# A change to a kernel

A Trainium2 kernel in Tile. Each change is traced through the code before it is run; then its result is given, and at the end why.

## The inputs

From the reference program:

~~~python
D_MODEL = 1024
BATCH = 1
SEQ = 512
DEPTH = 2
CHUNK = 64
D_MIX = D_MODEL
D_ATTN = D_MIX // 2
D_RG = D_MIX // 4
D_S5 = D_MIX - D_ATTN - D_RG
ATTN_HEAD_DIM = 64
ATTN_HEADS = D_ATTN // ATTN_HEAD_DIM
N_PREV_CHUNKS = 8
BAND = (N_PREV_CHUNKS + 1) * CHUNK
REL_CLIP = 128
RG_CONV_WIDTH = 4
RG_BLOCKS = 4
RG_BLOCK_DIM = D_RG // RG_BLOCKS
RG_C = 8.0
S5_GROUP_DIM = 16
S5_GROUPS = D_S5 // S5_GROUP_DIM
S5_STATE = 64
D_IN = 3 * D_ATTN + 2 * D_RG + D_S5
FFN_DIM = 2816
N_EXPERTS = 8
TOP_K = 2
EXPERT_DIM = 2816
EXPERT_BLOCK = 128
N_DENSE = (DEPTH + 1) // 2
N_MOE = DEPTH // 2
EPS = 1e-6
kernel_name = "hybrid_chunk_attn_rglru_s5_moe"
_first_inputs = setup_inputs
_narrow_inputs = setup_inputs
~~~

The reference program's inputs, by name, type and shape:

~~~text
x: float32 [1, 512, 1024]
norm_mix_g: float32 [2, 1024]
w_in: float32 [2, 1024, 2304]
attn_rel_bias: float32 [2, 8, 257]
rg_conv_w: float32 [2, 4, 256]
rg_conv_b: float32 [2, 256]
rg_wx: float32 [2, 4, 64, 64]
rg_bx: float32 [2, 256]
rg_wa: float32 [2, 4, 64, 64]
rg_ba: float32 [2, 256]
rg_lambda: float32 [2, 256]
s5_a_re: float32 [2, 16, 64]
s5_a_im: float32 [2, 16, 64]
s5_log_dt: float32 [2, 16]
s5_b_re: float32 [2, 16, 64, 16]
s5_b_im: float32 [2, 16, 64, 16]
s5_c_re: float32 [2, 16, 16, 64]
s5_c_im: float32 [2, 16, 16, 64]
s5_d: float32 [2, 256]
s5_w_glu: float32 [2, 256, 256]
g_group: float32 [2, 1024]
w_out: float32 [2, 1024, 1024]
norm_ffn_g: float32 [2, 1024]
ffn_w1: float32 [1, 1024, 2816]
ffn_w3: float32 [1, 1024, 2816]
ffn_w2: float32 [1, 2816, 1024]
moe_router: float32 [1, 1024, 8]
moe_w1: float32 [1, 8, 1024, 2816]
moe_w3: float32 [1, 8, 1024, 2816]
moe_w2: float32 [1, 8, 2816, 1024]
final_norm_g: float32 [1024]
~~~

## The kernel

This version passes the check below. Parts that the changes do not touch are left out, as marked.

~~~python
import math
from contextlib import ExitStack
import numpy as np
import concourse.bass as bass
import concourse.tile as tile
from concourse import mybir
from concourse.bass import ds
from concourse._compat import with_exitstack
F32 = mybir.dt.float32
F16 = mybir.dt.float16
I32 = mybir.dt.int32
U32 = mybir.dt.uint32
AF = mybir.ActivationFunctionType
OP = mybir.AluOpType
SP = mybir.EngineType.SP
S = 512
D = 1024
NB = S // 128
KD = D // 128
H = 8
FF = 2816
NF = FF // 128
NE = 8
NG = 16
WS = 1024.0
AS = 16.0
GS = 4.0
OUT_S = 1.0 / (WS * AS)
EPS = 1e-6
CAPS = [256, 240, 192, 176, 144, 128, 112, 80]
PAIRS = [(0, 7), (1, 6), (2, 5), (3, 4)]
BASE = [sum(CAPS[:i]) for i in range(NE)]
OVB = sum(CAPS)
def _max_overflow_blocks():
    best = {(0, S): 0}
    state = {(0, 2 * S, S): 0}
    for r in range(NE):
        nxt = {}
        for (_, left, top), nb in state.items():
            for blocks in range(0, (S + 127) // 128 + 1):
                c_min = 0 if blocks == 0 else CAPS[r] + 128 * (blocks - 1) + 1
                if c_min > min(left, top):
                    break
                key = (r + 1, left - c_min, top)
                nxt[key] = max(nxt.get(key, -1), nb + blocks)
        state = nxt
    return max(state.values())
AHEAD = 5
RAW_BUFS = 3
WS_BUFS = 7
T4_BUFS = 26
T2_BUFS = 12
MAXOV = _max_overflow_blocks()
ROWS = OVB + 128 * MAXOV
class Ctx:
    pass
@with_exitstack
def tile_trunk(ctx: ExitStack, tc: tile.TileContext, a: dict, out: bass.AP, dbg=None, upto=99):
    nc = tc.nc
    dbg = dbg or {}
    V, A, P, T, SY = nc.vector, nc.scalar, nc.gpsimd, nc.tensor, nc.sync
    cpool = ctx.enter_context(tc.tile_pool(name="cpool", bufs=1))
    t4p = ctx.enter_context(tc.tile_pool(name="t4p", bufs=T4_BUFS))
    t2p = ctx.enter_context(tc.tile_pool(name="t2p", bufs=T2_BUFS))
    smp = ctx.enter_context(tc.tile_pool(name="smp", bufs=4))
    rawp = ctx.enter_context(tc.tile_pool(name="rawp", bufs=RAW_BUFS))
    wsp = ctx.enter_context(tc.tile_pool(name="wsp", bufs=WS_BUFS))
    psp = ctx.enter_context(tc.tile_pool(name="psp", bufs=8, space=bass.MemoryType.PSUM))
    drp = ctx.enter_context(tc.tile_pool(name="drp", bufs=1, space=bass.MemoryType.DRAM))
    ctx.enter_context(tc.manual_schedule())
    def t4(shape, dt=F32, name="t"):
        return t4p.tile(shape, dt, tag="t4", name=name)
    def t2(shape, dt=F32, name="s"):
        return t2p.tile(shape, dt, tag="t2", name=name)
    def bank(shape=None, name="ps"):
        return psp.tile(shape or [128, 512], F32, tag="b", name=name)
    def sm(cols, dt=F32, name="sm", bufs=4, tag=None):
        return smp.tile([128, cols], dt, tag=tag or f"sm{name}{cols}", name=name, bufs=bufs)
    def dump(name, ap):
        if name in dbg:
            P.dma_start(dbg[name], ap)
    xt = [cpool.tile([128, D], F32, name=f"x{b}") for b in range(NB)]
    cst = cpool.tile([128, a["cst"].shape[1]], F32, name="cst")
    ident = cst[:, 0:128]
    triu = cst[:, 128:256]
    iota = cst[:, 256:512]
    ones = cst[:, 512:640]
    caps_r = cst[:, 640:648]
    base_r = cst[:, 648:656]
    s5p = cpool.tile([128, 3, 16], F32, name="s5p")
    rgp = cpool.tile([128, 2, 2, 8], F32, name="rgp")
    gcol = cpool.tile([128, 2, 2, 2], F32, name="gcol")
    pcn = cpool.tile([128, 3, 16], F32, name="pcn")
    for i, v in enumerate((-0.5, math.e, -1.0)):
        P.memset(pcn[:, i], v)
    gb = {}
    def load_gain(key, ap, q=A):
        gb[key] = t4([128, D], name=f"g{key}")
        q.dma_start(gb[key], bass.AP(tensor=ap.tensor, offset=ap.offset, ap=[[0, 128], [1, D]]))
    A.dma_start(s5p, a["s5p"])
    SY.dma_start(xt[0], a["x"][0:128, :])
    load_gain(("mix", 0), a["norm_mix_g"][0], SY)
    SY.dma_start(cst[:, 0:128], a["cst"][:, 0:128])
    SY.dma_start(xt[1], a["x"][128:256, :])
    def late_loads():
        A.dma_start(rgp, a["rgp"])
        A.dma_start(gcol, a["gcol"])
        A.dma_start(cst[:, 128:], a["cst"][:, 128:])
    chunks = []
    units = []
    W = Ctx()
    W.n_dma = W.n_split = W.pos = 0
    W.raw, W.left, W.done = {}, {}, {}
    def w_add(src, n, to=None):
        c = len(chunks)
        chunks.append((src, n))
        for o in range(0, n, 1024):
            units.append((c, o, min(1024, n - o), to))
    def w_pump(most=1 << 30):
        while W.n_dma < min(most, len(chunks)) and len(W.left) < RAW_BUFS:
            src, n = chunks[W.n_dma]
            t = rawp.tile([128, 2048], F32, tag="raw", name="raw")
            SY.dma_start(t[:, :n], src() if callable(src) else src)
            W.raw[W.n_dma] = t
            W.left[W.n_dma] = (n + 1023) // 1024
            W.n_dma += 1
    def w_split(dst=None):
        c, o, n, _ = units[W.n_split]
        r = W.raw[c][:, o:o + n]
        if dst is None:
            h = wsp.tile([128, 1024], F16, tag="wh", name="wh")
            lo = wsp.tile([128, 1024], F16, tag="wl", name="wl")
            W.done[W.n_split] = (h, lo)
            h, lo = h[:, :n], lo[:, :n]
        else:
            h, lo = dst
        A.activation(h, r, AF.Copy, scale=WS)
        V.scalar_tensor_tensor(lo, r, WS, h, op0=OP.mult, op1=OP.subtract)
        W.n_split += 1
        W.left[c] -= 1
        if W.left[c] == 0:
            del W.left[c], W.raw[c]
            w_pump()
    def w_ahead(n):
        while W.n_split < min(W.pos + n, len(units)) and units[W.n_split][3] is None:
            w_split()
    def w_get(ahead=AHEAD):
        w_ahead(ahead)
        r = W.done.pop(W.pos)
        W.pos += 1
        return r
    def w_to(dst):
        assert W.n_split == W.pos and units[W.n_split][3] is not None
        w_split(dst)
        W.pos += 1
    for l in range(2):
        for c in range(9):
            w_add(a["win"][l, c], 2048)
        for c in range(4):
            w_add(a["wout"][l, c], 2048, to="wo")
        if l == 0:
            for f in range(NF):
                w_add(a["fw13"][f], 2048)
            for c in range(KD):
                w_add(a["fw2"][c, :, 0:2048], 2048)
                w_add(a["fw2"][c, :, 2048:2816], 768)
    w_pump(1)
    for b in (2, 3):
        SY.dma_start(xt[b], a["x"][b * 128:(b + 1) * 128, :])
    w_pump()
    def rsqrt_col(ss, n, inv, tagn):
        v = sm(n, name="rv")
        P.tensor_scalar(v, ss, inv, EPS, op0=OP.mult, op1=OP.add)
        y = sm(n, name=f"rw{tagn}")
        P.tensor_tensor(y, v, pcn[:, 0, 0:n], op=OP.pow)
        return y
    def mul(o, x, y, e=None):
        (e or V).tensor_tensor(o, x, y, op=OP.mult)
    def add(o, x, y, e=None):
        (e or V).tensor_tensor(o, x, y, op=OP.add)
    def sub(o, x, y, e=None):
        (e or V).tensor_tensor(o, x, y, op=OP.subtract)
    tcount = [0]
    def tv(n, dt=F32):
        tcount[0] += 1
        return smp.tile([128, n], dt, tag=f"tv{n}_{dt}", name=f"tv{tcount[0]}", bufs=18)
    RND = 12582912.0
    def fma(o, x, c, y, n):
        t = tv(n)
        P.tensor_scalar(t, x, c, None, op0=OP.mult)
        add(o, t, y, P)
    def horner(x, coef, last, n):
        y = tv(n)
        P.tensor_scalar(y, x, coef[0], coef[1], op0=OP.mult, op1=OP.add)
        for c in coef[2:]:
            mul(y, y, x, P)
            P.tensor_scalar(y, y, c, None, op0=OP.add)
        if last is not None:
            mul(y, y, last, P)
        return y
    def vexp(o, x, n):
        P.tensor_tensor(o, pcn[:, 1, 0:n], x, op=OP.pow)
    def vrcp(o, x, n):
        P.tensor_tensor(o, x, pcn[:, 2, 0:n], op=OP.pow)
    def vround(k):
        P.tensor_scalar(k, k, RND, None, op0=OP.add)
        P.tensor_scalar(k, k, RND, None, op0=OP.subtract)
    def vsincos(so, co, y, n):
# ... lines 209 to 218 left out
        cf = ((0.0, -1 / 3628800.), (1 / 362880., 1 / 40320.), (-1 / 5040., -1 / 720.), (1 / 120., 1 / 24.),
              (-1 / 6., -0.5), (1.0, 1.0))
        sc = sm(2 * n, name="sc", bufs=1).rearrange("p (i n) -> p i n", i=2)
        cc = sm(2 * n, name="cc", bufs=1).rearrange("p (i n) -> p i n", i=2)
        for i in range(2):
            P.memset(sc[:, i], cf[0][i])
# ... lines 225 to 248 left out
    NP = 16
    are, aim, ldt = s5p[:, 0], s5p[:, 1], s5p[:, 2]
    pc = cpool.tile([128, 16, NP], F32, name="pc")
    dt_, ex, sn, cs, a_re, a_im, f_re, f_im, r8, c8, s8 = (pc[:, i] for i in range(11))
    sp4 = cpool.tile([128, 2, 2, 2], F32, name="sp4")
    rgh = cpool.tile([128, 2, 2, 2], F32, name="rgh")
# ... lines 255 to 277 left out
    def small_params2():
# ... lines 279 to 282 left out
        for i in range(3):
            c_, s_ = (c8, s8) if i == 2 else (tv(NP), tv(NP))
            t1 = tv(NP)
            mul(t1, s, s, P)
# ... lines 287 to 290 left out
    def rg_params():
# ... lines 292 to 294 left out
        P.tensor_scalar(lv.rearrange("p (l h) -> p l h", l=2), lam, -1.0, None, op0=OP.mult)
        P.tensor_scalar(z, lv, 0.0, None, op0=OP.max)
        P.tensor_scalar(ng, lv, 0.0, None, op0=OP.min)
        sub(ng, ng, z, P)
        vexp(z, ng, n)
# ... lines 300 to 304 left out
        p = horner(q2, [1 / 17., 1 / 15., 1 / 13., 1 / 11., 1 / 9., 1 / 7., 0.2, 1 / 3., 1.0], q, n)
        P.tensor_scalar(lv, lv, 0.0, None, op0=OP.max)
        fma(p, p, 2.0, lv, n)
        pv = p.rearrange("p (l h) -> p l h", l=2)
# ... lines 309 to 311 left out
    def cmul(o_re, o_im, x_re, x_im, y_re, y_im, tmp, e):
        t1, t2 = tmp
        mul(t1, x_re, y_re, e)
        mul(t2, x_im, y_im, e)
        sub(o_re, t1, t2, e)
        mul(t1, x_re, y_im, e)
        mul(t2, x_im, y_re, e)
        add(o_im, t1, t2, e)
    def s5_prep(l):
        Z = Ctx()
        j = slice(8 * l, 8 * l + 8)
        e = P
        def a0(e=P):
# ... lines 325 to 344 left out
            Z.nci = Z.bb[:, 2]
        big = lambda t: t.unsqueeze(2).to_broadcast([128, 8, 8, 16])
        pwb = lambda i, o: Z.pw[:, i, o:o + 8].rearrange("p k j -> p j k").unsqueeze(3).to_broadcast([128, 8, 8, 16])
        def a1(e=V):
            Z.wb = [t4([128, 8, 8, 16], name=f"wb{i}") for i in range(2)]
            tm = [t4([128, 8, 8, 16], name=f"wbt{i}") for i in range(2)]
            cmul(Z.wb[0], Z.wb[1], big(Z.bb[:, 0]), big(Z.bb[:, 1]), pwb(0, 0), pwb(1, 0), tm, e)
        def a2(e=P):
            Z.ca = [t4([128, 8, 8, 16], name=f"ca{i}") for i in range(2)]
            t1, t2_ = [t4([128, 8, 8, 16], name=f"cat{i}") for i in range(2)]
            cr, ci = Z.bc[:, :, 2], Z.nci
            mul(t1, big(cr), pwb(0, 1), e)
            mul(t2_, big(ci), pwb(1, 1), e)
            add(Z.ca[0], t1, t2_, e)
            mul(t1, big(ci), pwb(0, 1), e)
            mul(t2_, big(cr), pwb(1, 1), e)
            sub(Z.ca[1], t1, t2_, e)
        def a3(e=P):
# ... lines 363 to 365 left out
            E = Z.E
# ... lines 367 to 386 left out
        def a4():
            Z.wbT = [t4([128, 8, 128], name=f"wbT{i}") for i in range(2)]
            for i in range(2):
                for h in range(2):
                    ps = bank([128, 4, 128])
                    for q in range(4):
                        T.transpose(ps[:, q], Z.wb[i][:, 4 * h + q].rearrange("p s c -> p (s c)"), ident)
                    A.activation(Z.wbT[i][:, 4 * h:4 * h + 4], ps, AF.Copy)
            Z.wb = None
        def a5():
            Z.K = [t4([16, 8, 8, 16], name=f"K{i}") for i in range(2)]
            for q in range(2):
# ... lines 399 to 406 left out
                for par in range(2):
                    A.activation(Z.K[par][:, 4 * q:4 * q + 4], pss[par], AF.Copy)
            dd = t2([16, NG, 16], name="dd")
            A.dma_start(dd, a["s5d"][:, l])
# ... lines 411 to 414 left out
        def a6():
            Z.wt = [t4([128, 8, 128], name=f"wt{i}") for i in range(2)]
            for i in range(2):
                P.memset(Z.wt[i], 0.0)
        def a7():
            for i in range(2):
                for k in range(8):
                    A.dma_start(Z.wt[i][16 * k:16 * k + 16, :, 16 * (7 - k):128],
                                Z.K[i][:, :, 0:k + 1].rearrange("p g l c -> p g (l c)"))
            Z.K = None
        Z.steps = [a0, a1, a2, a3, a4, a5, a6, a7]
        return Z
    def mm3(ps, wh, wl, xh, xl, start, stop):
        T.matmul(ps, wh, xh, start=start, stop=False)
        T.matmul(ps, wh, xl, start=False, stop=False)
        T.matmul(ps, wl, xh, start=False, stop=stop)
    def mm3t(ps, xh, xl, wh, wl, start, stop):
        T.matmul(ps, xh, wh, start=start, stop=False)
        T.matmul(ps, xh, wl, start=False, stop=False)
        T.matmul(ps, xl, wh, start=False, stop=stop)
    def split_ps(h, lo, ps, scale):
        A.activation(h, ps, AF.Copy, scale=scale)
        V.scalar_tensor_tensor(lo, ps, scale, h, op0=OP.mult, op1=OP.subtract)
    def norm1(b, g):
        ss = sm(1, name="ss")
        u = t4([128, D], name="u")
        A.activation(u, xt[b], AF.Square, accum_out=ss)
        r = rsqrt_col(ss, 1, 1.0 / D, "n")
        V.scalar_tensor_tensor(u, xt[b], r, g, op0=OP.mult, op1=OP.mult)
        return u
    def norm2(b, u, uh, ul):
        for hf in range(2):
            ps = bank([128, 4, 128])
            for q in range(4):
                T.transpose(ps[:, q], u[:, (4 * hf + q) * 128:(4 * hf + q + 1) * 128], ident)
            split_ps(uh[hf][:, :, b * 128:(b + 1) * 128], ul[hf][:, :, b * 128:(b + 1) * 128], ps, AS)
    def alloc_u(name):
        return [t4([128, 4, 512], F16, name=f"{name}{i}") for i in range(2)]
    def mixer(l, Z, side, n1, n2):
        st = Ctx()
        uh, ul = alloc_u("uh"), alloc_u("ul")
        us_d = drp.tile([256, 8, 64], F32, name=f"usd{l}")
        ys_d = drp.tile([256, 8, 64], F32, name=f"ysd{l}")
        def load_small():
            st.rgw = t2([128, 2, 2, 128], name="rgw")
            A.dma_start(st.rgw, a["rgw"][l])
            st.wg = t2([128, 2, 256], name="wg")
            A.dma_start(st.wg, a["wglu"][l])
            st.ga = t2([128, 512], name="ga_")
            g = a["g_group"][l]
            A.dma_start(st.ga, bass.AP(tensor=g.tensor, offset=g.offset, ap=[[0, 128], [1, 512]]))
        def proj_v(b, ws):
            ps = bank()
            m = slice(b * 128, b * 128 + 128)
            for c, (wh, wl) in enumerate(ws):
                for k in range(KD):
                    w = slice(k * 128, k * 128 + 128)
                    mm3t(ps[:, c * 128:(c + 1) * 128], uh[k // 4][:, k % 4, m], ul[k // 4][:, k % 4, m], wh[:, w], wl[:, w],
                         k == 0, k == KD - 1)
            A.activation(st.v[b // 2][:, b % 2], ps, AF.Copy, scale=OUT_S)
        def proj(out, scale=OUT_S, rr=None):
            wh, wl = w_get()
            ps = bank()
            for k in range(KD):
                w = slice(k * 128, k * 128 + 128)
                mm3(ps, wh[:, w], wl[:, w], uh[k // 4][:, k % 4], ul[k // 4][:, k % 4], k == 0, k == KD - 1)
            A.activation(out, rr(ps) if rr else ps, AF.Copy, scale=scale)
        def rg_conv(i):
            if i == 0:
                st.xc = t4([128, 2, 512], name="xc")
            w = rgp[:, l, i]
            o = st.xc[:, i]
            x0 = st.xr[:, i]
            V.tensor_scalar(o, x0, w[:, 3:4], w[:, 4:5], op0=OP.mult, op1=OP.add)
            for k in (2, 1, 0):
                d = 3 - k
                V.scalar_tensor_tensor(o[:, d:512], x0[:, 0:512 - d], w[:, k:k + 1], o[:, d:512], op0=OP.mult, op1=OP.add)
        def rg_gates(gi):
            t = t4([128, 2, 512], name="tg")
            if gi:
                st.ta = t
            else:
                st.tx = t
            for i in range(2):
                ps = bank()
                T.matmul(ps, st.rgw[:, gi, i], st.xc[:, i], start=True, stop=True)
                A.activation(t[:, i], ps, AF.Tanh, scale=0.5, bias=rgh[:, l, i, gi:gi + 1])
        def rg_a():
            st.a = t4([128, 2, 512], name="ga")
            for i in range(2):
                A.activation(st.a[:, i], st.ta[:, i], AF.Exp, scale=sp4[:, l, i, 1:2], bias=sp4[:, l, i, 1:2])
            for i in range(2):
                A.activation(st.ta[:, i], st.ta[:, i], AF.Tanh, scale=sp4[:, l, i, 0:1], bias=sp4[:, l, i, 0:1])
            V.scalar_tensor_tensor(st.tx, st.tx, 1.0, st.xc, op0=OP.add, op1=OP.mult)
            mul(st.xc, st.a, st.a, P)
        def rg_b():
            V.scalar_tensor_tensor(st.ta, st.xc, 1.0, st.ta, op0=OP.add, op1=OP.mult)
            A.activation(st.ta, st.ta, AF.Sqrt)
            A.activation(st.gate, st.gate, AF.Gelu_apprx_tanh)
        def rg_scan():
            V.scalar_tensor_tensor(st.tx, st.tx, 0.5, st.ta, op0=OP.mult, op1=OP.mult)
            for i in range(2):
                V.tensor_tensor_scan(st.xc[:, i], st.a[:, i], st.tx[:, i], 0.0, op0=OP.mult, op1=OP.add)
            mul(st.gate, st.xc, st.gate, P)
            st.tx = st.a = st.ta = st.xc = None
        def fnorm(y, gi, k0, half):
            F = Ctx()
            def f1():
                F.sq = t4([128, 2, 512], name="sq")
                A.activation(F.sq, y(), AF.Square)
            def f2():
                ps = bank([128, 512])
                for b in range(NB):
                    for i in range(2):
                        T.matmul(ps[:, b:b + 1], F.sq[:, i, b * 128:(b + 1) * 128], ones[:, 0:1], start=(i == 0), stop=(i == 1))
                ss = sm(4, name="fss")
                V.tensor_copy(ss, ps[:, 0:4])
                r = rsqrt_col(ss, 4, half * half / 256.0, "f")
                F.r2 = sm(4, name="fr2")
                V.tensor_scalar(F.r2, r, half * AS, None, op0=OP.mult)
            def f3():
                pr = bank([128, 512])
                for b in range(NB):
                    T.matmul(pr[:, b * 128:(b + 1) * 128], F.r2[:, b:b + 1].to_broadcast([128, 128]), ident, start=True, stop=True)
                for i in range(2):
                    V.scalar_tensor_tensor(F.sq[:, i], y()[:, i], gcol[:, l, gi, i:i + 1], pr, op0=OP.mult, op1=OP.mult)
                A.activation(st.mh[1][:, k0:k0 + 2], F.sq, AF.Copy)
                sub(st.ml[1][:, k0:k0 + 2], F.sq, st.mh[1][:, k0:k0 + 2])
            return f1, f2, f3
        def s5_out():
            A.dma_start(us_d.rearrange("(h p) s c -> p h s c", h=2), st.us)
        def s5_in():
            st.U = t4([128, NG, 64], name="U")
            src = us_d.rearrange("(g ch) s c -> s ch g c", ch=16)
            for k in range(8):
                A.dma_start(st.U[16 * k:16 * k + 16], src[7 - k])
# ... lines 551 to 567 left out
        def s5_scan():
            rr = Z.R.rearrange("p j c -> p (j c)")
            tm = st.dm
            for i in range(2):
                V.tensor_tensor_scan(tm[i][:, 1].rearrange("p j c -> p (j c)"), rr,
                                     tm[i][:, 0].rearrange("p j c -> p (j c)"), 0.0, op0=OP.mult, op1=OP.add)
            st.sp = t4([128, 2, 8, 64], name="s5p_")
            P.memset(st.sp[:, :, :, 0:1], 0.0)
            er, ei = Z.E[:, 0, :, 0:63], Z.E[:, 1, :, 0:63]
            sr, si = tm[0][:, 1, :, 0:63], tm[1][:, 1, :, 0:63]
            cmul(st.sp[:, 0, :, 1:64], st.sp[:, 1, :, 1:64], sr, si, er, ei, (tm[0][:, 0, :, 0:63], tm[1][:, 0, :, 0:63]), P)
            st.dm = None
# ... lines 580 to 592 left out
        def s5_back1():
            dst = ys_d.rearrange("(g ch) s c -> s ch g c", ch=16)
            for s in range(8):
                A.dma_start(dst[s], st.ys[16 * s:16 * s + 16])
        def s5_back2():
            st.yT = t4([128, 2, 512], name="yT")
            A.dma_start(st.yT, ys_d.rearrange("(h p) s c -> p h (s c)", h=2))
        def s5_glu():
            st.y2 = t4([128, 2, 512], name="y2")
            for i in range(2):
                ps = bank()
                for k in range(2):
                    T.matmul(ps, st.wg[:, k, i * 128:(i + 1) * 128], st.yT[:, k], start=(k == 0), stop=(k == 1))
                tg = t2([128, 512], name="tg")
                A.activation(tg, ps, AF.Tanh, scale=0.5)
                yv = st.y2[:, i].rearrange("p (c s) -> p s c", s=8)
                V.scalar_tensor_tensor(yv, tg.rearrange("p (s c) -> p s c", s=8), 1.0,
                                       st.yT[:, i].rearrange("p (s c) -> p s c", s=8), op0=OP.add, op1=OP.mult)
            st.yT = None
        AT, bias, osb = {}, {}, {}
        def load_bias(hp):
            t = t4([128, 2, 512], name="bias")
            A.dma_start(t, a["bias"][l, hp])
            P.memset(t[0:64, :, 448:512], -1e30)
            bias[hp] = t
        def att_s(u):
            hp, qb = divmod(u, 4)
            n = 128 * (qb + 1)
            mx, nm, sl = sm(2, name="mx"), sm(2, name="nm"), sm(2, name="sl", bufs=8)
            sc = t4([128, 2, 512], name="sc")
            for s in range(2):
# ... lines 624 to 626 left out
                V.tensor_tensor_reduce(sc[:, s, :n], ps[:, :n], bias[hp][:, s, 512 - n:512], 1.0, -3.0e38,
                                       op0=OP.add, op1=OP.max, accum_out=mx[:, s:s + 1])
            V.tensor_scalar(nm, mx, -1.0, None, op0=OP.mult)
            for s in range(2):
                A.activation(sc[:, s, :n], sc[:, s, :n], AF.Exp, bias=nm[:, s:s + 1], accum_out=sl[:, s:s + 1])
            AT[u] = (sc, sl)
        def att_t(u):
# ... lines 634 to 637 left out
            for s in range(2):
# ... lines 639 to 641 left out
                if s == 0:
                    A.activation(pT[:, s, :n], ps[:, :n], AF.Copy)
                else:
                    V.tensor_copy(pT[:, s, :n], ps[:, :n])
            V.reciprocal(sl, sl)
            AT[u] = (pT, sl)
        def att_pv(u):
            hp, qb = divmod(u, 4)
            pT, sl = AT.pop(u)
            if hp == 0:
                osb[qb] = t2([128, 512], name="osb")
# ... lines 653 to 658 left out
            mul(osb[qb][:, hp * 128:(hp + 1) * 128].rearrange("p (s d) -> p s d", s=2), po,
                sl.unsqueeze(2).to_broadcast([128, 2, 64]))
        def att_o1(qb):
            ss = sm(1, name="ss")
            o = t2([128, 512], name="o")
            A.activation(o, osb[qb], AF.Square, accum_out=ss)
            r = rsqrt_col(ss, 1, 1.0 / 512, "n")
            V.scalar_tensor_tensor(o, osb[qb], r, st.ga, op0=OP.mult, op1=OP.mult)
            osb[qb] = o
        def att_o2(qb):
            if qb == 0:
                st.mh[0] = t4([128, 4, 512], F16, name="mh0")
                st.ml[0] = t4([128, 4, 512], F16, name="ml0")
            ps = bank([128, 4, 128])
            o = osb.pop(qb)
            for q in range(4):
                T.transpose(ps[:, q], o[:, q * 128:(q + 1) * 128], ident)
            split_ps(st.mh[0][:, :, qb * 128:(qb + 1) * 128], st.ml[0][:, :, qb * 128:(qb + 1) * 128], ps, AS)
        wo = []
        def load_wo():
            t = t4([128, 2, D], F16, name="wo")
            w_to((t[:, 0], t[:, 1]))
            wo.append(t)
        def w_out(b, hf):
            ps = bank()
            c = slice(hf * 512, hf * 512 + 512)
            m = slice(b * 128, b * 128 + 128)
            for k in range(KD):
                kk = (k + 4) % 8
                mm3t(ps, st.mh[kk // 4][:, kk % 4, m], st.ml[kk // 4][:, kk % 4, m], wo[kk][:, 0, c], wo[kk][:, 1, c],
                     k == 0, k == KD - 1)
            V.scalar_tensor_tensor(xt[b][:, c], ps, OUT_S, xt[b][:, c], op0=OP.mult, op1=OP.add)
        def run(key):
            for f in side.pop(key, []):
                f()
        st.v = [t4([128, 2, 512], name=f"v{i}") for i in range(2)]
        g = gb["mix", l]
        u = {0: norm1(0, g)}
        w_ahead(4)
        u[1] = norm1(1, g)
        norm2(0, u.pop(0), uh, ul)
        ws = [w_get(4 - c) for c in range(4)]
        run("start")
        load_small()
        for b in range(NB):
            if b + 2 < NB:
                u[b + 2] = norm1(b + 2, g)
            if b + 1 < NB:
                norm2(b + 1, u.pop(b + 1), uh, ul)
            if b == NB - 1:
                w_ahead(2)
            proj_v(b, ws)
            run(("v", b))
        ws = None
        st.us = t4([128, 2, 8, 64], name="us")
        for i in range(2):
            proj(st.us[:, i].rearrange("p s c -> p c s"), rr=lambda ps: ps.rearrange("p (c s) -> p c s", s=8))
        run("us")
        st.xr = t4([128, 2, 512], name="xr")
        proj(st.xr[:, 0])
        s5_out()
        proj(st.xr[:, 1])
        run("xr")
        st.gate = t4([128, 2, 512], name="gate")
        rg_conv(0)
        proj(st.gate[:, 0])
        rg_conv(1)
        st.xr = None
        s5_in()
        proj(st.gate[:, 1])
        run("gate")
        rg_gates(1)
        st.q, st.k = [None, None], [None, None]
        def qk(i, isk):
            o = st.k if isk else st.q
            if i % 2 == 0:
                o[i // 2] = t4([128, 2, 512], name="k" if isk else "q")
            proj(o[i // 2][:, i % 2], OUT_S if isk else OUT_S * 0.125)
        qk(0, 0)
        rg_gates(0)
        load_bias(0)
        qk(0, 1)
        run("k0")
        rg_a()
        st.mh = [None, t4([128, 4, 512], F16, name="mh1")]
        st.ml = [None, t4([128, 4, 512], F16, name="ml1")]
        f1, f2, f3 = fnorm(lambda: st.gate, 0, 0, 1.0)
        e1, e2, e3 = fnorm(lambda: st.y2, 1, 2, 0.5)
        q = lambda i: qk(i, 0)
        k = lambda i: qk(i, 1)
        pre = {0: [lambda: q(1), rg_b], 1: [lambda: k(1), rg_scan], 4: [lambda: q(2)], 5: [lambda: k(2)],
               8: [lambda: q(3)], 9: [lambda: k(3)]}
        post = {1: [s5_state], 2: [f1, s5_scan], 3: [f2], 4: [f3, s5_y], 5: [s5_back1],
                6: [s5_back2], 8: [s5_glu], 9: [e1], 10: [e2], 11: [e3, load_wo, load_wo],
                12: [load_wo, load_wo, lambda: att_o1(0)],
                13: [load_wo, load_wo, lambda: att_o1(1), lambda: att_o2(0)],
                14: [load_wo, load_wo, lambda: att_o1(2), lambda: w_out(0, 0)],
                15: [lambda: att_o1(3), lambda: att_o2(1), lambda: w_out(0, 1), lambda: att_o2(2), lambda: w_out(1, 0), lambda: att_o2(3)]}
        if l == 0:
            late = {2: [s5_state], 3: [f1, s5_scan], 4: [f2], 5: [f3, s5_y], 6: [s5_back1], 7: [s5_back2],
                    9: [s5_glu], 10: [e1], 11: [e2, load_wo, load_wo]}
            post[1] = []
            post.update(late)
            post[12] = [e3] + post[12]
            post[8] = []
        att_s(0)
        att_s(1)
        for u_ in range(16):
            if u_ + 2 < 16:
                att_s(u_ + 2)
            if u_ == 0:
                att_t(0)
            for f in pre.get(u_, []):
                f()
            if u_ + 1 < 16:
                att_t(u_ + 1)
            att_pv(u_)
            for f in post.get(u_, []):
                f()
            run(u_)
            if u_ in (0, 4, 8):
                load_bias(u_ // 4 + 1)
        u[0] = n1(0)
        w_out(1, 1)
        n2(0, u.pop(0))
        w_out(2, 0)
        u[1] = n1(1)
        w_out(2, 1)
        n2(1, u.pop(1))
        w_out(3, 0)
        u[2] = n1(2)
        w_ahead(AHEAD)
        w_out(3, 1)
        n2(2, u.pop(2))
        u[3] = n1(3)
        return u
    hh = {}
    def make_norm(key, l, tok=None):
        def n1(b):
            u = norm1(b, gb[key, l])
            if tok is not None:
                t = t4([128, 2, D], F16, name="tok")
                tok.append(t)
                A.activation(t[:, 0], u, AF.Copy, scale=AS)
                V.scalar_tensor_tensor(t[:, 1], u, AS, t[:, 0], op0=OP.mult, op1=OP.subtract)
            return u
        def n2(b, u):
            if b == 0:
                hh["h"], hh["l"] = alloc_u("fh"), alloc_u("fl")
            norm2(b, u, hh["h"], hh["l"])
        return n1, n2
    Z0 = s5_prep(0)
    n1, n2 = make_norm("ffn", 0)
    z = Z0.steps
    side = {"start": [late_loads], ("v", 1): [small_params, z[0], z[3], z[2], rg_params], "xr": [z[1]], "k0": [z[4]],
            0: [z[5], z[6]], 1: [z[7]], 9: [lambda: load_gain(("ffn", 0), a["norm_ffn_g"][0])]}
    u = mixer(0, Z0, side, n1, n2)
    Z0 = None
    for b in range(NB):
        dump(f"xm0_{b}", xt[b])
    if upto < 1:
        return
    y_d = drp.tile([ROWS, D], F32, name="y_d")
    zt = t4([128, D], name="zt")
    P.memset(zt, 0.0)
    for i in range(MAXOV):
        P.dma_start(y_d[OVB + 128 * i:OVB + 128 * i + 128], zt)
    Z1 = s5_prep(1)
    z1 = dict(zip((2, 3, 5, 7, 11, 13, 15, 17), Z1.steps))
    def ffn_dense():
        gh, gl = [], []
        def evac(f, pp):
            if f % 4 == 0:
                gh.append(t4([128, 4, 512], F16, name="gh"))
                gl.append(t4([128, 4, 512], F16, name="gl"))
            sl = t2([128, 512], name="slu")
            A.activation(sl, pp[0], AF.Silu, scale=OUT_S)
            V.scalar_tensor_tensor(sl, pp[1], OUT_S * GS, sl, op0=OP.mult, op1=OP.mult)
            A.activation(gh[-1][:, f % 4], sl, AF.Copy)
            sub(gl[-1][:, f % 4], sl, gh[-1][:, f % 4])
        def half(ps, ws, c):
            wh, wl = ws
            for k in range(KD):
                w = slice(k * 128, k * 128 + 128)
                mm3(ps[:, c], wh[:, w], wl[:, w], hh["h"][k // 4][:, k % 4, c], hh["l"][k // 4][:, k % 4, c], k == 0, k == KD - 1)
        lo, hi, al = slice(0, 384), slice(384, 512), slice(0, 512)
        for f in range(NF):
            pp = [bank(), bank()]
            if f == 0:
                ws = [w_get(), w_get()]
                for m in range(2):
                    half(pp[m], ws[m], lo)
                n2(3, u.pop(3))
                for m in range(2):
                    half(pp[m], ws[m], hi)
            else:
                for m in range(2):
                    half(pp[m], w_get(), al)
            evac(f, pp)
            if f in z1:
                z1[f]()
        hh["h"] = hh["l"] = None
        sc = 1.0 / (GS * WS)
        for dt in range(KD):
            ws = [w_get(AHEAD if dt < 6 else 3) for _ in range(3)]
            ps = bank([128, NB, 128])
            for b in range(NB):
                m = slice(b * 128, b * 128 + 128)
                for f in range(NF):
                    wh, wl = ws[f // 8]
                    c = slice((f % 8) * 128, (f % 8) * 128 + 128)
                    mm3t(ps[:, b], gh[f // 4][:, f % 4, m], gl[f // 4][:, f % 4, m], wh[:, c], wl[:, c], f == 0, f == NF - 1)
            c = slice(dt * 128, dt * 128 + 128)
            for b in range(NB):
                V.scalar_tensor_tensor(xt[b][:, c], ps[:, b], sc, xt[b][:, c], op0=OP.mult, op1=OP.add)
            if dt == 4:
                load_gain(("mix", 1), a["norm_mix_g"][1])
    ffn_dense()
    for b in range(NB):
# ... lines 878 to 880 left out
    tok = []
    n1, n2 = make_norm("ffn", 1, tok)
    side = {9: [lambda: load_gain(("ffn", 1), a["norm_ffn_g"][1])]}
    u = mixer(1, Z1, side, n1, n2)
    Z1 = None
    n2(3, u.pop(3))
    for b in range(NB):
        dump(f"xm1_{b}", xt[b])
    if upto < 3:
        return
    rt = cpool.tile([128, KD, NE], F32, name="rt")
    P.dma_start(rt, a["router"])
    rth = cpool.tile([128, 2, KD, NE], F16, name="rth")
    A.activation(rth[:, 0], rt, AF.Copy, scale=WS)
    V.scalar_tensor_tensor(rth[:, 1], rt, WS, rth[:, 0], op0=OP.mult, op1=OP.subtract)
    tri16 = cpool.tile([128, 2, 128], F16, name="tri16")
    V.tensor_copy(tri16[:, 0], triu)
    V.tensor_copy(tri16[:, 1], ones)
    def rtile(name, shape, dt=F32):
        return cpool.tile([128] + shape, dt, name=name)
# ... lines 901 to 911 left out
    for b in range(NB):
        V.max(mx[:, b], lg[:, b])
        V.max_index(ix[:, b], mx[:, b], lg[:, b])
    ixf = rtile("ixf", [2, NB])
# ... lines 916 to 924 left out
    for k in range(2):
        V.tensor_tensor(oh[:, k], i8.unsqueeze(1).to_broadcast([128, NB, NE]),
                        ixf[:, k].unsqueeze(2).to_broadcast([128, NB, NE]), op=OP.is_equal)
    m16 = rtile("m16", [NB, NE], F16)
    add(m16, oh[:, 0], oh[:, 1])
    psr = bank([128, NB + 1, NE])
# ... lines 931 to 934 left out
    for b in range(NB):
        T.matmul(psr[:, NB], tri16[:, 1], m16[:, b], start=(b == 0), stop=(b == NB - 1))
    pos = rtile("pos", [NB + 1, NE])
    V.tensor_copy(pos, psr)
    cnt = pos[:, NB]
    cso = rtile("cso", [8])
    cix = rtile("cix", [8], U32)
    V.max(cso, cnt)
    V.max_index(cix, cso, cnt)
    _, es = nc.values_load_multi_w_load_instructions(cix.bitcast(I32)[0:1, 0:NE], engines=[SP], min_val=0, max_val=NE - 1)
    def ld13(r, f):
        w_add(lambda: a["mw13"][ds(es[r], 1), f].rearrange("a p c -> p (a c)"), 2048)
    def ld2(r, c):
        for o, n in ((0, 2048), (2048, 768)):
            w_add(lambda o=o, n=n: a["mw2"][ds(es[r], 1), c, :, o:o + n].rearrange("a p c -> p (a c)"), n)
    for pair in PAIRS:
        for f in range(NF):
# ... lines 952 to 975 left out
    sub(dl, dl, tq)
    bc = lambda t: t.unsqueeze(1).to_broadcast([128, NB, NE])
    sl = rtile("sl", [NB, NE])
    V.tensor_tensor(sl, pos[:, 0:NB], bc(ecap), op=OP.is_ge)
    mul(sl, sl, bc(dl))
    add(sl, sl, pos[:, 0:NB])
    add(sl, sl, bc(ebase))
    slot = rtile("slot", [2, NB])
    for k in range(2):
        mul(oh[:, k], oh[:, k], sl)
    V.tensor_reduce(slot, oh, axis=mybir.AxisListType.X, op=OP.add)
# ... lines 987 to 991 left out
    ib = iota[:, 0:MAXOV].unsqueeze(2).to_broadcast([128, MAXOV, NE])
    bo = lambda t: t.unsqueeze(1).to_broadcast([128, MAXOV, NE])
    V.tensor_tensor(ob[:, 0], ib, bo(ost), op=OP.is_ge)
    V.tensor_tensor(ob[:, 1], ib, bo(cum), op=OP.is_lt)
# ... lines 996 to 1002 left out
    class Expert:
        def __init__(self, N, rows):
            self.N, self.rows = N, rows
            self.nblk = (N + 127) // 128
            self.small = N <= 128
        def hilo(self, name, tiles):
            r = []
            for i in range(tiles):
                if self.small:
                    t = t4([128, 2, 8, 128], F16, name=name)
                    r.append((t[:, 0, :, :self.N], t[:, 1, :, :self.N]))
                else:
                    r.append(tuple(t4([128, 8, 256], F16, name=name)[:, :, :self.N] for _ in range(2)))
            return r
        def onehot(self, rel):
            N = self.N
            self.ohs = t2([128, NB, 256], F16, name="ohs")
            tmp = t2([128, NB, 256], F16, name="oht")
            for b in range(NB):
                V.tensor_scalar(tmp[:, b, :N], iota[:, :N], rel[:, 0, b:b + 1], None, op0=OP.is_equal)
                V.scalar_tensor_tensor(self.ohs[:, b, :N], iota[:, :N], rel[:, 1, b:b + 1], tmp[:, b, :N],
                                       op0=OP.is_equal, op1=OP.add)
        def gather(self, d):
            N = self.N
            if d == 0:
                self.xg = self.hilo("xg", 1)[0]
            ps = bank([128, 2, 256])
            for i in range(2):
                for b in range(NB):
                    T.matmul(ps[:, i, :N], tok[b][:, i, d * 128:(d + 1) * 128], self.ohs[:, b, :N], start=(b == 0), stop=(b == NB - 1))
            A.activation(self.xg[0][:, d], ps[:, 0, :N], AF.Copy)
            V.tensor_copy(self.xg[1][:, d], ps[:, 1, :N])
            if d == KD - 1:
                self.ohs = None
        def up(self, f, get):
            N = self.N
# ... lines 1039 to 1043 left out
            for m in range(2):
                wh, wl = get()
                for k in range(KD):
                    w = slice(k * 128, k * 128 + 128)
                    mm3(ps[:, m, :N], wh[:, w], wl[:, w], self.xg[0][:, k], self.xg[1][:, k], k == 0, k == KD - 1)
            sg = t2([128, 2, 256], name="sg")
            gh, gl = self.g[f // 8]
            A.activation(sg[:, 0, :N], ps[:, 0, :N], AF.Silu, scale=OUT_S)
            V.scalar_tensor_tensor(sg[:, 1, :N], ps[:, 1, :N], OUT_S * GS, sg[:, 0, :N], op0=OP.mult, op1=OP.mult)
            A.activation(gh[:, f % 8], sg[:, 1, :N], AF.Copy)
            sub(gl[:, f % 8], sg[:, 1, :N], gh[:, f % 8])
            if f == NF - 1:
                self.xg = None
        def down(self, dt, get):
            N = self.N
            ps = bank()
            for f in range(NF):
                if f % 8 == 0:
                    wh, wl = get()
                c = slice((f % 8) * 128, (f % 8) * 128 + 128)
                gh, gl = self.g[f // 8]
                mm3(ps[:, :N], wh[:, c], wl[:, c], gh[:, f % 8], gl[:, f % 8], f == 0, f == NF - 1)
            self.yt = t2([128, 256], name="yt")
            A.activation(self.yt[:, :N], ps[:, :N], AF.Copy, scale=1.0 / (GS * WS))
            if dt == KD - 1:
                self.g = None
        def back(self, dt):
# ... lines 1071 to 1074 left out
            for i in range(self.nblk):
                n = min(128, self.N - 128 * i)
                T.transpose(self.pst[i][:n, (dt % 4) * 128:(dt % 4) * 128 + 128], self.yt[:, i * 128:i * 128 + n], ident)
                if dt % 4 == 3:
# ... lines 1079 to 1083 left out
    def rel_slots(off):
        rel = sm(2 * NB, name="rel").rearrange("p (k b) -> p k b", k=2)
        if isinstance(off, float):
            V.tensor_scalar(rel, slot, -off, None, op0=OP.add)
        else:
            V.tensor_scalar(rel, slot, off, None, op0=OP.subtract)
        return rel
    ex = [Expert(CAPS[r], lambda i, n, r=r: y_d[BASE[r] + 128 * i:BASE[r] + 128 * i + n]) for r in range(NE)]
    def prep(pair, d):
        for r in pair:
            if d == 0:
                ex[r].onehot(rel_slots(float(BASE[r])))
            ex[r].gather(d)
    for d in range(KD):
        prep(PAIRS[0], d)
    for p, pair in enumerate(PAIRS):
        for f in range(NF):
            for r in pair:
                ex[r].up(f, w_get)
        last = None
        for dt in range(KD):
            for r in pair:
                ex[r].down(dt, w_get)
                if last is not None:
                    ex[last[0]].back(last[1])
                last = (r, dt)
            if p + 1 < len(PAIRS):
                prep(PAIRS[p + 1], dt)
        ex[last[0]].back(last[1])
    nov = nc.values_load(obe[0:1, MAXOV:MAXOV + 1], min_val=0, max_val=MAXOV)
    with tc.For_i(0, nov, 1) as it:
        e = nc.values_load(obe[0:1, ds(it, 1)], engines=[SP], min_val=0, max_val=NE - 1)
        x = Expert(128, lambda i, n: y_d[ds(it * 128 + OVB, 128)])
        x.onehot(rel_slots(ctr))
        for d in range(KD):
            x.gather(d)
        jobs = [(lambda f=f: a["mw13"][ds(e, 1), f], 2048) for f in range(NF)]
        for c in range(KD):
            jobs += [(lambda c=c: a["mw2"][ds(e, 1), c, :, 0:2048], 2048), (lambda c=c: a["mw2"][ds(e, 1), c, :, 2048:2816], 768)]
        todo = []
        def get():
            if not todo:
                src, n = jobs.pop(0)
                r = rawp.tile([128, 2048], F32, tag="raw", name="raw")
                SY.dma_start(r[:, :n], src().rearrange("a p c -> p (a c)"))
                for o in range(0, n, 1024):
                    m = min(1024, n - o)
                    h = wsp.tile([128, 1024], F16, tag="wh", name="wh")
                    lo = wsp.tile([128, 1024], F16, tag="wl", name="wl")
                    A.activation(h[:, :m], r[:, o:o + m], AF.Copy, scale=WS)
                    V.scalar_tensor_tensor(lo[:, :m], r[:, o:o + m], WS, h[:, :m], op0=OP.mult, op1=OP.subtract)
                    todo.append((h, lo))
            return todo.pop(0)
        for f in range(NF):
            x.up(f, get)
        for dt in range(KD):
            x.down(dt, get)
            x.back(dt)
        V.tensor_scalar(ctr, ctr, 128.0, None, op0=OP.add)
    load_gain("fin", a["final_norm_g"])
    for b in range(NB):
        for k in range(2):
            yg = t4([128, D], name="yg")
            P.indirect_dma_start(out=yg, out_offset=None, in_=y_d[:, :],
                                 in_offset=bass.IndirectOffsetOnAxis(ap=sloti[:, k, b:b + 1], axis=0))
            V.scalar_tensor_tensor(xt[b], yg, gt[:, k, b:b + 1], xt[b], op0=OP.mult, op1=OP.add)
        dump(f"xf1_{b}", xt[b])
        ss = sm(1, name="ss")
        o = t4([128, D], name="of")
        A.activation(o, xt[b], AF.Square, accum_out=ss)
        r = rsqrt_col(ss, 1, 1.0 / D, "n")
        V.scalar_tensor_tensor(o, xt[b], r, gb["fin"], op0=OP.mult, op1=OP.mult)
        SY.dma_start(out[b * 128:(b + 1) * 128], o)
def _skew_index():
    i = np.arange(128)[:, None]
    j = np.arange(512)[None, :]
    return np.clip(i + 384 - j, -128, 128) + 128
def pack(inputs):
    f = {k: np.asarray(v) for k, v in inputs.items()}
    c = np.ascontiguousarray
    o = {}
    o["x"] = c(f["x"].reshape(S, D))
    w = f["w_in"]
    qk = [w[:, :, o + 128 * i:o + 128 * i + 128] for i in range(4) for o in (0, 512)]
    w = np.concatenate([w[:, :, 1024:1536], w[:, :, 2048:2304], w[:, :, 1536:2048]] + qk, axis=2)
    o["win"] = c(w.reshape(2, 8, 128, 9, 2, 128).transpose(0, 3, 2, 4, 1, 5)).reshape(2, 9, 128, 2048)
    o["wout"] = c(f["w_out"].reshape(2, 4, 2, 128, 1024).transpose(0, 1, 3, 2, 4)).reshape(2, 4, 128, 2048)
    def w13(w1, w3):
        n = w1.shape[0]
        t = np.stack([w1.reshape(n, 8, 128, NF, 128), w3.reshape(n, 8, 128, NF, 128)], axis=1)
        return c(t.transpose(0, 4, 3, 1, 2, 5)).reshape(n, NF, 128, 2048)
    def w2(w_):
        n = w_.shape[0]
        return c(w_.reshape(n, NF, 128, 8, 128).transpose(0, 3, 2, 1, 4)).reshape(n, 8, 128, FF)
# ... lines 1178 to 1181 left out
    o["router"] = c(f["moe_router"][0].reshape(8, 128, 8).transpose(1, 0, 2))
    for k in ("norm_mix_g", "norm_ffn_g", "g_group", "final_norm_g"):
        o[k] = c(f[k])
    o["gcol"] = c(f["g_group"][:, 512:].reshape(2, 2, 2, 128).transpose(3, 0, 1, 2))
    bias = f["attn_rel_bias"][:, :, _skew_index()]
    o["bias"] = c(bias.reshape(2, 4, 2, 128, 512).transpose(0, 1, 3, 2, 4))
    hp = lambda t: t.reshape(2, 2, 128).transpose(2, 0, 1)
    cw = f["rg_conv_w"].reshape(2, 4, 2, 128).transpose(3, 0, 2, 1)
    o["rgp"] = c(np.concatenate([cw] + [hp(f[k])[..., None] for k in ("rg_conv_b", "rg_bx", "rg_ba", "rg_lambda")], axis=3))
# ... lines 1191 to 1197 left out
    o["s5p"] = c(sp.reshape(3, 2, 8, 2, 64).transpose(3, 4, 0, 1, 2)).reshape(128, 3, 16)
    cr = lambda t: t.transpose(0, 1, 3, 2)
    bc = np.stack([f["s5_b_re"], f["s5_b_im"], cr(f["s5_c_re"]), cr(f["s5_c_im"])])
    o["s5bc"] = c(bc.reshape(4, 2, 8, 2, 64, 16).transpose(1, 3, 4, 2, 0, 5)).reshape(2, 128, 8, 4, 16)
# ... lines 1202 to 1212 left out
def kernel(**inputs):
    import concourse.bacc as _bacc
    from concourse.bass_utils import run_bass_kernel_spmd as _run
    arrays = pack(inputs)
    nc = _bacc.Bacc("TRN2", target_bir_lowering=False, num_devices=1)
    aps = {k: nc.dram_tensor(k, v.shape, mybir.dt.from_np(v.dtype), kind="ExternalInput").ap() for k, v in arrays.items()}
    out = nc.dram_tensor("out", (S, D), F32, kind="ExternalOutput").ap()
    with tile.TileContext(nc) as tc:
        tile_trunk(tc, aps, out)
    r = _run(nc, [arrays], core_ids=[0])
    return r.results[0]["out"].reshape(1, S, D)
~~~

## The check

Each version is built for the chip and then run in the instruction-level simulator with its race detector on. The run must end, and the outputs must be finite and agree with the reference within bounds. A version can fail by a data race, a semaphore race, a deadlock, NaN or inf, wrong values, a read of memory that it has not written, or a refusal by the build. The simulator fills memory that was never written with NaN and refuses most reads of bytes that still belong to an earlier tile. Tile gives a tile its slot at its first write; tiles of one tag take their slots in the order in which the code first writes them, while other ready work may be reordered; a deadlock over slots is found when the kernel is built.

## Change 1, to the kernel above

~~~diff
--- before.py
+++ after.py
@@ -45,10 +45,12 @@
                 nxt[key] = max(nxt.get(key, -1), nb + blocks)
         state = nxt
     return max(state.values())
-AHEAD = 5
-RAW_BUFS = 3
-WS_BUFS = 7
-T4_BUFS = 26
+AHEAD = 4
+HI_AHEAD = 6
+RAW_BUFS = 4
+WH_BUFS = 8
+WL_BUFS = 6
+T4_BUFS = 24
 T2_BUFS = 12
 MAXOV = _max_overflow_blocks()
 ROWS = OVB + 128 * MAXOV
@@ -64,7 +66,7 @@
     t2p = ctx.enter_context(tc.tile_pool(name="t2p", bufs=T2_BUFS))
     smp = ctx.enter_context(tc.tile_pool(name="smp", bufs=4))
     rawp = ctx.enter_context(tc.tile_pool(name="rawp", bufs=RAW_BUFS))
-    wsp = ctx.enter_context(tc.tile_pool(name="wsp", bufs=WS_BUFS))
+    wsp = ctx.enter_context(tc.tile_pool(name="wsp", bufs=1))
     psp = ctx.enter_context(tc.tile_pool(name="psp", bufs=8, space=bass.MemoryType.PSUM))
     drp = ctx.enter_context(tc.tile_pool(name="drp", bufs=1, space=bass.MemoryType.DRAM))
     ctx.enter_context(tc.manual_schedule())
@@ -109,8 +111,8 @@
     chunks = []
     units = []
     W = Ctx()
-    W.n_dma = W.n_split = W.pos = 0
-    W.raw, W.left, W.done = {}, {}, {}
+    W.n_dma = W.n_hi = W.n_lo = W.pos = 0
+    W.raw, W.left, W.done, W.hi = {}, {}, {}, {}
     def w_add(src, n, to=None):
         c = len(chunks)
         chunks.append((src, n))
@@ -124,34 +126,49 @@
             W.raw[W.n_dma] = t
             W.left[W.n_dma] = (n + 1023) // 1024
             W.n_dma += 1
-    def w_split(dst=None):
-        c, o, n, _ = units[W.n_split]
+    def w_hi():
+        c, o, n, to = units[W.n_hi]
+        h = None
+        if to is None:
+            h = wsp.tile([128, 1024], F16, tag="wh", name="wh", bufs=WH_BUFS)
+            A.activation(h[:, :n], W.raw[c][:, o:o + n], AF.Copy, scale=WS)
+        W.hi[W.n_hi] = h
+        W.n_hi += 1
+    def w_lo(dst=None):
+        if W.n_hi == W.n_lo:
+            w_hi()
+        c, o, n, _ = units[W.n_lo]
         r = W.raw[c][:, o:o + n]
+        h = W.hi.pop(W.n_lo)
         if dst is None:
-            h = wsp.tile([128, 1024], F16, tag="wh", name="wh")
-            lo = wsp.tile([128, 1024], F16, tag="wl", name="wl")
-            W.done[W.n_split] = (h, lo)
+            lo = wsp.tile([128, 1024], F16, tag="wl", name="wl", bufs=WL_BUFS)
+            W.done[W.n_lo] = (h, lo)
             h, lo = h[:, :n], lo[:, :n]
         else:
             h, lo = dst
-        A.activation(h, r, AF.Copy, scale=WS)
+            A.activation(h, r, AF.Copy, scale=WS)
         V.scalar_tensor_tensor(lo, r, WS, h, op0=OP.mult, op1=OP.subtract)
-        W.n_split += 1
+        W.n_lo += 1
         W.left[c] -= 1
         if W.left[c] == 0:
             del W.left[c], W.raw[c]
             w_pump()
-    def w_ahead(n):
-        while W.n_split < min(W.pos + n, len(units)) and units[W.n_split][3] is None:
-            w_split()
-    def w_get(ahead=AHEAD):
-        w_ahead(ahead)
+    def w_ahead(n, nh=None):
+        nh = n if nh is None else nh
+        while W.n_lo < min(W.pos + n, len(units)) and units[W.n_lo][3] is None:
+            w_lo()
+        while W.n_hi < min(W.pos + nh, len(units)) and units[W.n_hi][0] in W.raw:
+            if units[W.n_hi][3] is None and W.n_hi - W.pos >= WH_BUFS - 1:
+                break
+            w_hi()
+    def w_get(ahead=AHEAD, hi=HI_AHEAD):
+        w_ahead(ahead, max(ahead, hi))
         r = W.done.pop(W.pos)
         W.pos += 1
         return r
     def w_to(dst):
-        assert W.n_split == W.pos and units[W.n_split][3] is not None
-        w_split(dst)
+        assert W.n_lo == W.pos and units[W.n_lo][3] is not None
+        w_lo(dst)
         W.pos += 1
     for l in range(2):
         for c in range(9):
@@ -1128,8 +1145,8 @@
                 SY.dma_start(r[:, :n], src().rearrange("a p c -> p (a c)"))
                 for o in range(0, n, 1024):
                     m = min(1024, n - o)
-                    h = wsp.tile([128, 1024], F16, tag="wh", name="wh")
-                    lo = wsp.tile([128, 1024], F16, tag="wl", name="wl")
+                    h = wsp.tile([128, 1024], F16, tag="wh", name="wh", bufs=WH_BUFS)
+                    lo = wsp.tile([128, 1024], F16, tag="wl", name="wl", bufs=WL_BUFS)
                     A.activation(h[:, :m], r[:, o:o + m], AF.Copy, scale=WS)
                     V.scalar_tensor_tensor(lo[:, :m], r[:, o:o + m], WS, h[:, :m], op0=OP.mult, op1=OP.subtract)
                     todo.append((h, lo))
~~~

### Trace

1. Hunks in order.
 - Constants: `AHEAD` 5→4, new `HI_AHEAD = 6`, `RAW_BUFS` 3→4, `WS_BUFS` replaced by `WH_BUFS = 8` and `WL_BUFS = 6`, `T4_BUFS` 26→24. Tags touched: raw, wh, wl, t4.
 - Pool `wsp`: default `bufs=1`, with per-tile `bufs` given at each call.
 - `W` state: `n_split` becomes `n_hi` and `n_lo`; new dict `W.hi`.
 - `w_split` becomes `w_hi` (ScalarE fp16 high part into wh) and `w_lo` (VectorE residual into wl).
 - `w_ahead(n, nh)`, `w_get(ahead, hi)` and `w_to` are rewritten on the two counters.
 - The overflow loop's `get()` passes the new `bufs` values.

2. Space. The raw ring goes from 3 × 8 KiB = 24 to 32 KiB. The weight halves go from 7 × 4 = 28 KiB to 8 × 2 + 6 × 2 = 28 KiB. The t4 pool goes from 26 × 4 = 104 to 96 KiB. The changes are +8, 0 and −8, so the total is unchanged.

3. Operands and names. `w_hi` writes `h[:, :n]` on ScalarE from fp32 SBUF, and `w_lo` reads the same `h` and the same raw slice on VectorE. These are the previous instruction forms. For a `to` unit, `w_hi` stores `None` and writes nothing; `w_lo(dst)` then runs `A.activation(h, r, AF.Copy, scale=WS)` into the wo tile before the residual. No half is read unwritten.

4. Could a raw tile be dropped while a high part still needs it? `W.left[c]` is decremented only in `w_lo`, and `w_lo` starts with `if W.n_hi == W.n_lo: w_hi()`. The high part therefore always precedes the residual, and a look-ahead high part requires `units[W.n_hi][0] in W.raw`. That suspicion closes.

5. Does look-ahead respect the 8 wh slots? The guard is `W.n_hi - W.pos >= WH_BUFS - 1`. It counts from `W.pos`, so tiles already popped but still held by the caller are not counted. The callers that hold several are the mixer's `ws` (4), the FFN's f = 0 step (2) and the down steps (3).

6. Mixer start, layer 0, by hand. `w_ahead(4)` gives `nh = 4`: units 0–3 get both halves. Chunks 0 and 1 leave `W.raw`, and `w_pump` brings in chunks 4 and 5, so `W.raw` holds chunks 2–5, which are units 4–11.
 Then `ws = [w_get(4 - c) for c in range(4)]` runs with `hi` at its default 6, as no second argument is passed:
 - c=0, pos 0: `w_ahead(4, 6)`, limit 6: high parts 4 and 5.
 - c=1, pos 1: `w_ahead(3, 6)`, limit 7: high part 6.
 - c=2, pos 2: limit 8: high part 7. Eight wh tiles are now written.
 - c=3, pos 3: `w_ahead(1, 6)`, limit 9. `W.n_hi` is 8, and 8 − 3 = 5 is below 7, so the guard does not break. Chunk 4 is in `W.raw`. High part 8 is emitted: a ninth wh tile.

7. Who frees a slot for the ninth? Units 0–3 sit in `ws` and are read by every `proj_v(b, ws)` up to b = 3. Units 4–7 are read only by the later `proj` calls. The earliest release is thus the end of `proj_v(3, ws)` on TensorE.

8. What must happen before `proj_v(3)`? It reads `uh` and `ul` columns of block 3, written by `norm2(3, ...)`, whose `split_ps` begins with `A.activation(h, ps, AF.Copy, scale=scale)`. Before it, `norm1(2)` and `norm1(3)` run `A.activation(u, xt[b], AF.Square, accum_out=ss)`. All of these ScalarE instructions are written after high part 8. The PSUM page of the Trainium skill gives ScalarE's queue as strict FIFO, so in written order ScalarE waits at unit 8, `norm1(2)`, `norm2(1)` and everything behind it never run, and `proj_v(3)` never reads the last of `ws`. The wait is a cycle.

9. Could the scheduler move those ScalarE instructions ahead of high part 8? None of them needs unit 8, and other ready work may in general be reordered, which would break the cycle. Against that, the kernel enters `tc.manual_schedule()`. The passing code's shrinking arguments `4 - c`, which kept exactly four units split while `ws` was held, limited look-ahead at this very place. The fault is strong, though not beyond a reordering scheduler.

10. The other holders. In the down steps the third `w_get` at pos p+2 has limit p+8, so units p..p+7 make eight tiles: it fits. The FFN's f = 0 step has the second get at p+1 with limit p+7: seven tiles. For wl, the mixer holds 4 and `w_ahead(2)` at b = 3 adds 2, making 6: it fits.

11. Does t4 hold with 24? Layer 0 around the end of trip `u_ = 0`, printed tiles: `uh`/`ul` 4, `v` 2, q and k 2, `gate` 1, `xc`, `ta`, `tx`, `a` 4, `U` 1, bias 1, `ca` 2, `wbT` 2. That is 19 (`E`, whose allocation is unseen, would make 20; that `ca` and `wbT` live on into `s5_y` and `s5_state` is likewise unseen). Then `K` 2 and `wt` 2 come from `run(0)`, giving 23. `load_bias(1)` makes 24 and `att_s(3)`'s `sc` makes 25, even with `sc` of unit 2 already released by TensorE.

12. What frees one there? `rg_scan` drops four tiles, but its VectorE scan is written after `att_s(3)`'s `tensor_tensor_reduce` into `sc`. `a7` drops `K` by ScalarE DMAs written after that unit's `Exp`, which needs `sc`. Bias 0 is last read by the same `att_s(3)` instruction. In written order nothing frees, so this is a second slot cycle. With 26 slots the same 25 tiles fit. It leans on unseen `a3`, `att_t`, `s5_state` and `s5_y` lines, so it only supports the first.

13. Dense FFN at f = 20: `gh`/`gl` 12, `hh` 4, `ca` 2, `wbT` 2, `wt` 2, and one for `E` if it is a t4 tile make 23. Experts at pair (3, 4): `tok` 4, `xg` 4, `g` 12 make 20. Both fit.

14. Overflow loop: `get()` holds two of each half at most, within 8 and 6. Closed.

15. Weighing. Values and races show no fault: every half is written under its own name before use. The first fault met is the ninth wh tile while `ws` pins four, with its release behind ScalarE work queued after it; the t4 cut adds a second cycle later. The forecast is a slot deadlock found at build. The doubt left is whether later ScalarE work may overtake unit 8.

Verdict before the run: it deadlocks (chance of passing: 12 in 100).

### Result

The version deadlocked.

~~~text
DeadlockException: Deadlock detected!
Tile wh_177 (needed by I-178, InstActivation from kernel.py::134) is waiting for a slot of tag 'wh' (without tag= or offset=, a tile's tag is its name) of pool 'wsp' (bufs=8); all of that tag's slots are held by wh_127, wh_131, wh_137, wh_141, wh_169, wh_171, wh_173, wh_175.
Tile raw_810 (needed by I-811, InstDMACopy from kernel.py::125) is waiting for a slot of tag 'raw' (without tag= or offset=, a tile's tag is its name) of pool 'rawp' (bufs=4); all of that tag's slots are held by raw_104, raw_106, raw_135, raw_145.
If the tiles on a line above must be live at the same time, raise bufs= for their tag or give some of them another tag.
  line 1237, in kernel: with tile.TileContext(nc) as tc:
~~~

## Trying a fix

Steps 6 to 8 found it: `wh_177` is unit 8's high part; the eight listed holders are units 0–7, and `raw_810` waits behind. `w_get(4 - c)` must limit high parts too. Steps 11 and 12's second cycle condemns `T4_BUFS = 24`; `RAW_BUFS = 3` pays for 26.

~~~diff
--- before.py
+++ after.py
@@ -48,8 +48,8 @@
 AHEAD = 4
 HI_AHEAD = 6
-RAW_BUFS = 4
+RAW_BUFS = 3
 WH_BUFS = 8
 WL_BUFS = 6
-T4_BUFS = 24
+T4_BUFS = 26
 T2_BUFS = 12
 MAXOV = _max_overflow_blocks()
@@ -715,5 +715,5 @@
         u[1] = norm1(1, g)
         norm2(0, u.pop(0), uh, ul)
-        ws = [w_get(4 - c) for c in range(4)]
+        ws = [w_get(4 - c, 4 - c) for c in range(4)]
         run("start")
         load_small()
~~~

While `ws` is held, look-ahead stops at unit 3, or at unit 4 in layer 1, where five high parts are already made by the end of the last down step. `w_ahead(2)` then reaches six of each half, within 8 and 6. Down steps peak at eight and six. Raw 24, halves 28 and t4 104 KiB equal the passing version's space, and t4 has its 26 slots again. The residue is an unseen `w_ahead` or `w_get` in the left-out expert lines. Chance of passing: 92 in 100.

The patched version passed the check.

The pass confirms the build and the simulated outputs; the patched version was not run on a chip. Limiting `hi` cures the mixer's cycle. Not proven is that the t4 cycle "condemns `T4_BUFS = 24`": it rests on left-out lines, and neither number was tried alone. Restoring 26 and 3 gives up the deeper raw ring and smaller t4 pool. The guard still misses held tiles; the down steps fill eight exactly.

## Why change 1 failed

The deciding rule, from the checker's message and the code, is that a tile waits until a slot of its tag is released, so where an engine's order is fixed, as `tc.manual_schedule()` fixes it here, a release that depends, directly or through other engines, on work queued behind the wait never comes. The guard counts from `W.pos` and misses tiles already popped but still held. Before the change one counter drove both halves, so the shrinking `4 - c` bounded the high parts too.

On a chip. The build stops while the instructions are being ordered, so no program exists and nothing reaches a chip.

On a chip. The build stops while the instructions are being ordered, so no program exists and nothing reaches a chip.

The trace in hindsight. Steps 6 to 8 decided it. Three clauses are not exact, without effect on the verdict. Step 7 says that units 4–7 are read only by the later `proj` calls, but their residuals in `w_lo` read the high parts too. It also puts the earliest release at the end of `proj_v(3, ws)`, but unit 0 is last read by the c = 0 matmuls of that call, before the matmuls of the other three units. Step 9 says that the passing code kept exactly four units split while `ws` was held, but that is true only until b = 3: `w_ahead(2)` there splits two more before `proj_v(3, ws)`, as step 10 itself counts. The doubt of step 9, whether later ScalarE work overtakes unit 8, is settled by the deadlock: none rescued it.

Steps 11 and 12 named a second slot cycle on t4, resting on left-out lines of `a3`, `att_t`, `s5_state` and `s5_y`. The message does not show it. The patched version has 26 t4 slots again, so its pass neither proves nor refutes that cycle.

To carry over. When look-ahead on a ring is bounded by a read position, count also the tiles already popped and still held by the caller, at each call that holds several. Where the sum exceeds the ring, check that the release that the look-ahead instruction waits for does not depend, directly or through other engines, on work queued behind that instruction.
